# A change to a kernel

A Trainium2 kernel in Tile. Each change is traced through the code before it is run; then its result is given, and at the end why.

## The inputs

From the reference program:

~~~python
D_MODEL = 1024
BATCH = 1
SEQ = 512
DEPTH = 1
CHUNK = 64
N_MEM = 256
EPS = 1e-6
NEG_INF = -1e30
N_NORMS = 6
BRANCH_DIM = D_MODEL // 2
N_BRANCH = 3
HEAD_DIM = 64
A_Q_HEADS = BRANCH_DIM // HEAD_DIM
A_KV_HEADS = 2
A_GROUP = A_Q_HEADS // A_KV_HEADS
A_Q_DIM = A_Q_HEADS * HEAD_DIM
A_KV_DIM = A_KV_HEADS * HEAD_DIM
WINDOW = 128
WINDOW_CHUNKS = WINDOW // CHUNK
ATT_BLOCK = 128
SGU_CHUNK = 128
SGU_GROUPS = 4
SGU_DIM = BRANCH_DIM
SGU_GROUP_DIM = SGU_DIM // SGU_GROUPS
POOL_WINDOWS = (2, 4, 8, 16)
POOL_GROUPS = 4
POOL_DIM = BRANCH_DIM
POOL_GROUP_DIM = POOL_DIM // POOL_GROUPS
IN_SIZES = (A_Q_DIM, A_KV_DIM, A_KV_DIM, SGU_DIM, SGU_DIM, POOL_DIM, N_BRANCH * D_MODEL)
IN_DIM = A_Q_DIM + 2 * A_KV_DIM + 2 * SGU_DIM + POOL_DIM + N_BRANCH * D_MODEL
MEM_HEADS = 4
MEM_HEAD_DIM = 128
MEM_DIM = MEM_HEADS * MEM_HEAD_DIM
D_FF = 4 * D_MODEL
MLA_HEADS = 8
MLA_Q_RANK = 384
MLA_KV_RANK = 256
MLA_NOPE_DIM = 64
MLA_ROPE_DIM = 32
MLA_V_DIM = 64
FOX_HEADS = 8
def setup_inputs(seed=0):
    out = dict(first_inputs(seed))
    for name, value in second_inputs(seed + 1).items():
        if name != "x":
            out[name + "_2"] = value
    return out
def setup_inputs(seed=0):
    import zlib
    import numpy as np
    out = dict(_drawn_inputs(seed))
    spreads = {}
    factors = {'attn_sinks': 8.0,
     'b_ada_2': 8.0,
     'norm1_g_2': 8.0,
     'mla_qa_g_2': 8.0,
     'mla_kva_g_2': 8.0,
     'w_uq_2': 4.902,
     'mla_q_g_2': 8.0,
     'mla_k_g_2': 8.0,
     'fox_q_g_2': 8.0,
     'fox_k_g_2': 8.0,
     'b_f_2': 4.184,
     'norm2_g_2': 8.0}
    for name, (base, spread) in spreads.items():
        noise = np.random.default_rng([zlib.crc32(name.encode()), seed]).standard_normal(out[name].shape)
        drawn = base * np.exp(spread * noise) if base else spread * noise
        out[name] = __import__('jax').numpy.asarray(drawn.astype(out[name].dtype))
    for name, factor in factors.items():
        out[name] = (out[name] * factor).astype(out[name].dtype)
    return out
~~~

## The kernel

This version passes the check below. Parts that the changes do not touch are left out, as marked.

~~~python
import math
from contextlib import ExitStack
import numpy as np
import concourse.bass as bass
import concourse.tile as tile
from concourse import mybir
from concourse._compat import with_exitstack
import concourse._compat as _compat
def _warn_once_fixed(msg, *args, **kwargs):
    kwargs.pop("level", None)
    pass
_compat.warn_once_per_call_stack = _warn_once_fixed
_compat.log.warn_once_per_call_stack = _warn_once_fixed
try:
    import concourse.bass as _b
    _b.log.warn_once_per_call_stack = _warn_once_fixed
except Exception:
    pass
FT = mybir.dt.float32
FR = mybir.dt.float32r
BF = mybir.dt.bfloat16
F16 = mybir.dt.float16
I32 = mybir.dt.int32
U32 = mybir.dt.uint32
AF = mybir.ActivationFunctionType
OP = mybir.AluOpType
AX = mybir.AxisListType
PSUM = bass.MemoryType.PSUM
DRAM = bass.MemoryType.DRAM
S = 512
D = 1024
KT = 8
EPS = 1e-6
NEG = -1e30
P_LAYOUT = [
# ... lines 36 to 44 left out
P_N = _n
C_LAYOUT = [
# ... lines 47 to 54 left out
C_N = _n
# ... lines 56 to 58 left out
    def put(name, a):
        a = np.asarray(a, f)
        c[:, C_COL[name]:C_COL[name] + a.shape[1]] = a
# ... lines 62 to 82 left out
def pack_fm(w, tiles):
    k = w.shape[0] // 128
    cols = np.concatenate(tiles)
    a = w[:, cols].reshape(k, 128, len(tiles), 128)
    return np.ascontiguousarray(a.transpose(2, 1, 0, 3))
def rng_tiles(lo, hi):
    return [np.arange(i, i + 128) for i in range(lo, hi, 128)]
def col(v):
    return np.asarray(v).reshape(-1, 128).T
# ... lines 92 to 98 left out
    tiles = [np.concatenate([np.arange(j * 64, j * 64 + 64), np.arange((4 + j) * 64, (4 + j) * 64 + 64)]) for j in range(4)]
# ... lines 100 to 146 left out
    def put(name, b):
        b = np.asarray(b)
        b = b.reshape(128, -1)
        p[:, P_COL[name]:P_COL[name] + b.shape[1]] = b
# ... lines 151 to 179 left out
def tile_kernel(ctx, tc, I, out):
    nc = tc.nc
    V, A, G, T = nc.vector, nc.scalar, nc.gpsimd, nc.tensor
    per = ctx.enter_context(tc.tile_pool(name="per", bufs=1))
    dram = ctx.enter_context(tc.tile_pool(name="dram", bufs=1, space=DRAM))
# ... lines 185 to 187 left out
    def open_psum(**bufs):
        st = ExitStack()
        pl.psum = st.enter_context(tc.tile_pool(name="psum", bufs=1, space=PSUM, reuse_waits="tile"))
        pl.banks = bufs
        return st
    def ps(name, tag, shape=(128, 512)):
        return pl.psum.tile(list(shape), FT, name=name, tag=tag, bufs=pl.banks[tag])
    x = per.tile([128, KT, S], FT, name="x")
    prm = per.tile([128, P_N], FT, name="prm")
    cst = per.tile([128, C_N], FT, name="cst")
    nc.sync.dma_start(x[:, 0], I["xT"][:, 0])
    nc.sync.dma_start(prm, I["params"])
    def P(name, j=0, n=1):
        return prm[:, P_COL[name] + j:P_COL[name] + j + n]
    def C(name, j=0, n=1):
        return cst[:, C_COL[name] + j:C_COL[name] + j + n]
    ident = C("ident", 0, 128)
    one = C("one")
    def g(name, dt=FT, shape=(128, 512)):
        return pl.g.tile(list(shape), dt, name=name, tag="g")
    def small(name, n, dt=FT):
        if n <= 8:
            return pl.sm.tile([128, n], dt, name=name, tag="s", bufs=40)
        return pl.sm.tile([128, n], dt, name=name, tag="sb", bufs=6)
    def split(h, l, src, scale=None, eng=None):
        if scale is None:
            A.activation(h, src, AF.Copy)
            (eng or V).tensor_tensor(l, src, h.bitcast(FT), op=OP.subtract)
        else:
            A.activation(h, src, AF.Copy, scale=scale)
            V.scalar_tensor_tensor(l, src, scale, h.bitcast(FT), op0=OP.mult, op1=OP.subtract)
    fillers = []
    count = [0]
    def fetch(ap, n=1024, eng=None):
        r = pl.w.tile([128, 1024], FT, name="wr", tag="wr", bufs=pl.nr)
        nc.sync.dma_start(r[:, :n], ap)
        h = pl.w.tile([128, 1024], FR, name="wh", tag="wh", bufs=pl.nh)
        l = pl.w.tile([128, 1024], FR, name="wl", tag="wl", bufs=pl.nh)
        split(h[:, :n], l[:, :n], r[:, :n], eng=eng)
        count[0] += 1
        if fillers and count[0] % 3 == 0:
            fillers.pop(0)()
        return h[:, :n], l[:, :n]
    def mm3(o, pairs):
        n = len(pairs)
        for j, ((wh, wl), (xh, xl)) in enumerate(pairs):
            T.matmul(o, wh, xh, start=j == 0, stop=False)
            T.matmul(o, wh, xl, start=False, stop=False)
            T.matmul(o, wl, xh, start=False, stop=j == n - 1)
    def linear(w, X, tag="mm"):
        h, l = w if isinstance(w, tuple) else fetch(w, len(X) * 128)
        h = h.rearrange("p (k c) -> p k c", c=128)
        l = l.rearrange("p (k c) -> p k c", c=128)
        o = ps("acc", tag)
        mm3(o, [((h[:, j], l[:, j]), X[j]) for j in range(len(X))])
        return o
    def linear2(w, X):
        k = len(X)
        h, l = w if isinstance(w, tuple) else fetch(w, 2 * k * 128)
        h = h.rearrange("p (m k c) -> p m k c", m=2, k=k)
        l = l.rearrange("p (m k c) -> p m k c", m=2, k=k)
        for a in range(2):
            o = ps("acc", "mm")
            mm3(o, [((h[:, a, j], l[:, a, j]), X[j]) for j in range(k)])
            yield o
    def ss_cols(o, sq, rhs):
        for t in range(sq.shape[-1] // 128):
            T.matmul(o[:, t], sq[:, t * 128:(t + 1) * 128], rhs, start=True, stop=True)
    def rsqrt_mean(dst, src, n, inv):
        v = small("vv", n)
        V.tensor_scalar(v, src, inv, EPS, op0=OP.mult, op1=OP.add)
        G.tensor_tensor(dst, v, mhalf[:, :n], op=OP.pow)
    def bcast(r, name, tag="tp", nt=4):
        o = ps(name, tag)
        for t in range(nt):
            T.transpose(o[:, t * 128:(t + 1) * 128], r[:, t:t + 1].to_broadcast([128, 128]), ident)
        return o
    def token_rstd(sq, dim, nt=4, name="rs"):
        o = ps(name + "_p", "tp")
        ov = o[:, :nt].rearrange("p (t c) -> p t c", c=1)
        ss_cols(ov, sq, one)
        r = small(name, nt)
        rsqrt_mean(r, o[:, :nt], nt, 1.0 / dim)
        return r
    class SumSq:
        def __init__(self, width=512, tag="sq"):
            self.acc, self.width, self.tag = None, width, tag
        def add(self, src):
            if self.width == 256:
                q = pl.bd.tile([128, 256], FT, name="sq", tag=self.tag, bufs=3)
            else:
                q = g("sq")
            A.activation(q, src, AF.Square)
            if self.acc is None:
                self.acc = q
            else:
                G.tensor_tensor(self.acc, self.acc, q, op=OP.add)
    st1 = ExitStack()
    pl.sm = st1.enter_context(tc.tile_pool(name="small", bufs=1))
    pl.w = st1.enter_context(tc.tile_pool(name="weights", bufs=1))
    pl.nr, pl.nh = 3, 4
    stg1 = ExitStack()
    pl.bd = stg1.enter_context(tc.tile_pool(name="boundary", bufs=1))
    pl.g = stg1.enter_context(tc.tile_pool(name="generic", bufs=32))
    sta = ExitStack()
    adp = sta.enter_context(tc.tile_pool(name="ada", bufs=1))
    st_ps = open_psum(mm=4, sc=2, tp=2)
    ada = {}
    def ada_unit(c, k):
        def run():
            r = pl.w.tile([128, 1024], FT, name="wr", tag="wr", bufs=pl.nr)
            nc.sync.dma_start(r, I["w_ada"][k * 128:(k + 1) * 128, c * 1024:(c + 1) * 1024])
            if k == 0:
                ada[c] = adp.tile([128, 1024], FT, name="adaacc", tag="adaacc", bufs=1)
                V.tensor_scalar(ada[c], r, silc[:, 0:1], None, op0=OP.mult)
            else:
                V.scalar_tensor_tensor(ada[c], r, silc[:, k:k + 1], ada[c], op0=OP.mult, op1=OP.add)
            if k == KT - 1:
                o = ps("ada_p", "tp")
                for j in range(8):
                    T.matmul(o[:, j:j + 1], ada[c][:, j * 128:(j + 1) * 128], one, start=True, stop=True)
                V.tensor_tensor(mod[:, c * 8:(c + 1) * 8], o[:, :8], P("b_ada", c * 8, 8), op=OP.add)
        return run
    ALL = slice(0, 512)
    HALVES = (slice(0, 256), slice(256, 512))
    class Gained:
        def __init__(self, j0):
            self.j0, self.X, self.R, self.ss = j0, [], None, {}
        def take(self, k, c=ALL):
            if len(self.X) == k:
                self.X.append((g("xh", FR), g("xl", FR)))
            h, l = self.X[k]
            split(h[:, c], l[:, c], x[:, k, c], P("g_norm", self.j0 + k))
            if k == 0:
                self.ss[c.start] = SumSq(c.stop - c.start, "sq2")
            self.ss[c.start].add(x[:, k, c])
        def finish(self, c=ALL):
            n = (c.stop - c.start) // 128
            r = token_rstd(self.ss[c.start].acc, D, nt=n, name="nr")
            rp = bcast(r, "nrb", nt=n)
            if self.R is None:
                self.R = g("R")
            V.tensor_copy(self.R[:, c], rp[:, :n * 128])
            return self.R
    class Collect:
        def __init__(self, j0, c=ALL):
            self.j0, self.c, self.n = j0, c, c.stop - c.start
            self.ys, self.ss = [], SumSq(self.n)
        def take(self, o, keep):
            if keep is not o:
                A.activation(keep, o, AF.Copy)
            self.ss.add(o)
            self.ys.append(keep)
        def finish(self, then):
            r = token_rstd(self.ss.acc, D, nt=self.n // 128, name="pr")
            rp = bcast(r, "prb", nt=self.n // 128)[:, :self.n]
            for k in range(KT):
                t = g("pt_")[:, :self.n]
                V.scalar_tensor_tensor(t, self.ys[k], P("g_norm", self.j0 + k), rp, op0=OP.mult, op1=OP.mult)
                (G if k in (2, 5) else V).tensor_tensor(x[:, k, self.c], x[:, k, self.c], t, op=OP.add)
                then(k, self.c)
    def part(X, c):
        return [(h[:, c], l[:, c]) for h, l in X]
    def linears_halved(ws_, X):
        os_ = [ps("acc", "mm") for _ in ws_]
        for c in HALVES:
            for (h, l), o in zip(ws_, os_):
                h_ = h.rearrange("p (k c) -> p k c", c=128)
                l_ = l.rearrange("p (k c) -> p k c", c=128)
                mm3(o[:, c], [((h_[:, j], l_[:, j]), p) for j, p in enumerate(part(X, c))])
        return os_
    w_first = [fetch(I["w_in"][m]) for m in (10,)]
    for k in range(1, KT):
        nc.sync.dma_start(x[:, k], I["xT"][:, k])
        if k == 2:
            w_first.append(fetch(I["w_in"][11]))
    nc.sync.dma_start(cst, I["consts"])
    w_first += [fetch(I["w_in"][m]) for m in (12, 13)]
    n0 = Gained(0)
    for k in range(KT):
        n0.take(k)
    X = n0.X
    identb = per.tile([128, 128], BF, name="identb")
    V.tensor_copy(identb, ident)
    maskw = per.tile([128, 256], BF, name="maskw")
# ... lines 373 to 375 left out
    maskc = per.tile([128, 128], BF, name="maskc")
    io = per.tile([128, 128], FT, name="io")
    G.iota(io, pattern=[[1, 128]], base=0, channel_multiplier=-1, allow_small_or_imprecise_dtypes=True)
    V.tensor_scalar(maskc, io, 0.0, NEG, op0=OP.is_gt, op1=OP.mult)
    mhalf = per.tile([128, 64], FT, name="mhalf")
    G.memset(mhalf, -0.5)
    mod = per.tile([128, 48], FT, name="mod")
    silc = per.tile([128, 8], FT, name="silc")
    first_p = [linear(w, X) for w in w_first]
    R = n0.finish()
    st2 = ExitStack()
    br = st2.enter_context(tc.tile_pool(name="branches", bufs=1))
    def proj_in(m):
        return linear(I["w_in"][m], X)
    def branch_tiles():
        h = br.tile([128, 4, 512], FR, name="bh", tag="bh", bufs=2)
        l = br.tile([128, 4, 512], FR, name="bl", tag="bl", bufs=2)
        return h, l
    branch = {}
    ws = g("ws").rearrange("p (g i) -> p g i", g=4)
    nc.sync.dma_start(ws, I["w_s"])
    G.memset(ws[64:128, :, 0:64], 0.0)
    bs = g("bs").rearrange("p (g i) -> p g i", g=4)
    nc.sync.dma_start(bs, bass.AP(tensor=I["b_s"].tensor, offset=I["b_s"].offset, ap=[[0, 128], [128, 4], [1, 128]]))
    gs = g("gs")
    nc.sync.dma_start(gs, bass.AP(tensor=I["g_sgu"].tensor, offset=I["g_sgu"].offset, ap=[[0, 128], [1, 512]]))
    def gelu_in(o):
        z = g("suz")
        V.tensor_tensor(z, o, R, op=OP.mult)
        A.activation(z, z, AF.Gelu_apprx_tanh)
        return z
    sv = [gelu_in(o) for o in first_p]
    u = [gelu_in(proj_in(m)) for m in range(6, 10)]
    vn = []
    for t in range(4):
# ... lines 411 to 413 left out
        z = g("vn")
        ss = small("ss", 1)
        A.activation(z, o, AF.Square, accum_out=ss)
        r = small("rsv", 1)
        rsqrt_mean(r, ss, 1, 1.0 / 512)
        V.scalar_tensor_tensor(z, o, r, gs, op0=OP.mult, op1=OP.mult)
        vn.append(z)
    yh, yl = branch[1] = branch_tiles()
    for c in range(4):
        o = ps("sp", "sc")
        for n in range(4):
            T.matmul(o[:, n * 128:(n + 1) * 128], vn[n][:, c * 128:(c + 1) * 128], ws[:, c], start=True, stop=True)
        z = g("spz")
        V.tensor_tensor(z.rearrange("p (n i) -> p n i", n=4), o.rearrange("p (n i) -> p n i", n=4),
                        bs[:, c:c + 1].to_broadcast([128, 4, 128]), op=OP.add)
        V.tensor_tensor(z, z, u[c], op=OP.mult)
        split(yh[:, c], yl[:, c], z)
    A.activation(silc, P("c", 0, 8), AF.Tanh, scale=0.5)
    V.scalar_tensor_tensor(silc, silc, 1.0, P("c", 0, 8), op0=OP.add, op1=OP.mult)
    V.tensor_scalar(silc, silc, 0.5, None, op0=OP.mult)
    for c in range(6):
        for k in range(KT):
            fillers.append(ada_unit(c, k))
    wp = g("wp").rearrange("p (g d) -> p g d", g=4)
    nc.sync.dma_start(wp, I["w_pool"])
    yh, yl = branch[2] = branch_tiles()
    for gi, w in enumerate((2, 4, 8, 16)):
        o = proj_in(14 + gi)
        c = br.tile([128, 528], FT, name="pc", tag="pc", bufs=2)
        G.memset(c[:, :16], 0.0)
        V.tensor_tensor(c[:, 16:], o, R, op=OP.mult)
        a = c
        step, lo = 1, 0
        while step < w:
            lo += step
            b = br.tile([128, 528], FT, name="pb", tag="pb", bufs=2)
            V.tensor_tensor(b[:, lo:], a[:, lo:], a[:, lo - step:528 - step], op=OP.add)
            a = b
            step *= 2
        d = g("pd")
        V.scalar_tensor_tensor(d, a[:, 16:], 1.0 / w, c[:, 16:], op0=OP.mult, op1=OP.subtract)
        f = small("pf", 16)
        V.tensor_tensor(f, a[:, 16:32], C("poolinv", gi * 16, 16), op=OP.mult)
        V.tensor_tensor(d[:, :16], f, c[:, 16:32], op=OP.subtract)
        o = ps("po", "sc")
        T.matmul(o, wp[:, gi], d, start=True, stop=True)
        split(yh[:, gi], yl[:, gi], o, P("pool_scale", gi))
    q = []
    for m in range(5):
        o = proj_in(m)
        d = g("qk")
        V.tensor_tensor(d, o, R, op=OP.mult)
        q.append(d)
    kk = q.pop()
    o = proj_in(5)
    vf = g("vf")
    V.tensor_tensor(vf, o, R, op=OP.mult)
    vt_p = ps("vt_p", "tp")
    for t in range(4):
        T.transpose(vt_p[:, t * 128:(t + 1) * 128], vf[:, t * 128:(t + 1) * 128], ident)
    vt = g("vt")
    A.activation(vt, vt_p, AF.Copy)
    NG = 8
    gate_of = {}
    order = [(n, m) for n in (1, 2, 0) for m in range(KT)]
    merged = []
    def gate(j):
        if j >= len(order):
            return
        n, m = order[j]
        o = proj_in(18 + n * 8 + m)
        t = br.tile([128, 512], FT, name="gate", tag="gate", bufs=NG)
        V.tensor_tensor(t, o, R, op=OP.mult)
        A.activation(t, t, AF.Tanh, scale=0.5)
        gate_of[n, m] = t
    def project(i, n, mps=range(4)):
        bh, bl = branch[n]
        for mp in mps:
            for a, o in enumerate(linear2(I["w_branch"][n * 4 + mp], [(bh[:, k], bl[:, k]) for k in range(4)])):
                m = 2 * mp + a
                gt = gate_of[n, m]
                if i == 0:
                    y = g("merged")
                    V.scalar_tensor_tensor(y, gt, 1.0, o, op0=OP.add, op1=OP.mult)
                    merged.append(y)
                else:
                    V.scalar_tensor_tensor(gt, gt, 1.0, o, op0=OP.add, op1=OP.mult)
                    G.tensor_tensor(merged[m], merged[m], gt, op=OP.add)
                gate(i * 8 + m + NG)
    for j in range(NG):
        gate(j)
    project(0, 1)
    yh, yl = branch[0] = branch_tiles()
    soft = {}
    def win_scores(n, kv):
        c0 = 128 if n == 0 else 0
        rows = slice(kv * 64, kv * 64 + 64)
        out_ = []
        for pr in range(2):
            s = ps("s", "sc").rearrange("p (a k) -> p a k", a=2)
            for a in range(2):
                j = 2 * pr + a
                T.matmul(s[:, a, c0:], q[j][rows, n * 128:(n + 1) * 128],
                         kk[rows, (n - 1) * 128 + c0:(n + 1) * 128], start=True, stop=False)
                T.matmul(s[:, a, c0:], identb, maskw[:, c0:], start=False, stop=True)
            sk = P("sinks", 4 * kv + 2 * pr, 2)
            mx = small("mx", 2)
            V.reduce_max(mx, s[:, :, c0:], axis=AX.X)
            nm = small("nm", 2)
            V.scalar_tensor_tensor(nm, mx, 0.125, sk, op0=OP.mult, op1=OP.max)
            V.tensor_scalar(nm, nm, -1.0, None, op0=OP.mult)
            se = small("se", 2)
            V.tensor_tensor(se, sk, nm, op=OP.add)
            A.activation(se, se, AF.Exp)
            p = g("p").rearrange("p (a k) -> p a k", a=2)
            sm = small("sm", 2)
            for a in range(2):
                A.activation(p[:, a, c0:], s[:, a, c0:], AF.Exp, bias=nm[:, a:a + 1], scale=0.125,
                             accum_out=sm[:, a:a + 1])
            V.tensor_tensor(sm, sm, se, op=OP.add)
            V.reciprocal(sm, sm)
            for a in range(2):
                V.tensor_scalar(p[:, a, c0:], p[:, a, c0:], sm[:, a:a + 1], None, op0=OP.mult)
            out_.append(p)
        soft[n, kv] = out_
    def win_values(n):
        kbs = [1] if n == 0 else [0, 1]
        pts = {}
        for kv in range(2):
            for kb in kbs:
                pp = ps("pt_p", "tp")
                for j in range(4):
                    T.transpose(pp[:, j * 128:(j + 1) * 128], soft[n, kv][j // 2][:, j % 2, kb * 128:(kb + 1) * 128], ident)
                pts[kv, kb] = g("pt")
                if kb == 0:
                    V.tensor_copy(pts[kv, kb], pp)
                else:
                    A.activation(pts[kv, kb], pp, AF.Copy)
        o = ps("o", "tp")
        for kb in kbs:
            b = n - 1 + kb
            for kv in range(2):
                T.matmul(o[kv * 64:kv * 64 + 64], vt[:, b * 128 + kv * 64:b * 128 + kv * 64 + 64], pts[kv, kb],
                         start=kb == kbs[0], stop=kb == kbs[-1], skip_group_check=True)
        split(yh[:, :, n * 128:(n + 1) * 128], yl[:, :, n * 128:(n + 1) * 128], o.rearrange("p (j c) -> p j c", j=4))
    for n in range(4):
        win_scores(n, 0)
        win_scores(n, 1)
        project(1, 2, (n,))
        if n:
            win_values(n - 1)
    win_values(3)
    project(2, 0)
    M = []
    for m in range(KT):
        h, l = g("mh", FR), g("ml", FR)
        split(h, l, merged[m], 0.5)
        M.append((h, l))
    y1 = Collect(8)
    for m in range(KT):
        y1.take(linear(I["w_out"][m], M), g("y"))
    st2.close()
    st2 = ExitStack()
    mp_ = st2.enter_context(tc.tile_pool(name="mem", bufs=1, reuse_waits="tile"))
    mem = mp_.tile([128, KT, 256], FT, name="mem")
    nc.sync.dma_start(mem, I["memT"])
    MX = []
    mh = mp_.tile([128, KT, 256], FR, name="mh_")
    ml = mp_.tile([128, KT, 256], FR, name="ml_")
    mss = SumSq(256)
    for k in range(KT):
        split(mh[:, k], ml[:, k], mem[:, k], P("g_mem", k))
        MX.append((mh[:, k], ml[:, k]))
        mss.add(mem[:, k])
    rm = token_rstd(mss.acc, D, nt=2, name="nmr")
    rm_p = bcast(rm, "nmb", nt=2)
    Rm = mp_.tile([128, 256], FT, name="Rm")
    V.tensor_copy(Rm, rm_p[:, :256])
    mk = mp_.tile([128, 4, 256], FT, name="mk")
    mv = mp_.tile([128, 2, 512], FT, name="mv")
    n2 = Gained(16)
    y1.finish(n2.take)
    X = n2.X
    for m in range(4):
# ... lines 598 to 600 left out
        o = ps("acc", "mm")
        mm3(o[:, :256], [((h[:, j], l[:, j]), MX[j]) for j in range(KT)])
        V.tensor_tensor(mk[:, m], o[:, :256], Rm, op=OP.mult)
    ov = [ps("acc", "mm"), ps("acc", "mm")]
    for kp in range(4):
# ... lines 606 to 608 left out
        for t in range(2):
            tk = slice(t * 128, (t + 1) * 128)
            for a in range(2):
                k = 2 * kp + a
                T.matmul(ov[t], mh[:, k, tk], h[:, a], start=k == 0, stop=False)
                T.matmul(ov[t], ml[:, k, tk], h[:, a], start=False, stop=False)
                T.matmul(ov[t], mh[:, k, tk], l[:, a], start=False, stop=k == KT - 1)
    for t in range(2):
        A.activation(mv[:, t], ov[t], AF.Copy, scale=rm[:, t:t + 1])
    R = n2.finish()
    sc_m = 1.0 / math.sqrt(128)
    OM = []
    qms, pms = {}, {}
    def mem_query(hd):
        o = linear(I["w_q_mem"][hd], X)
        qms[hd] = g("qm")
        V.tensor_tensor(qms[hd], o, R, op=OP.mult)
    def mem_scores(hd):
        p = pms[hd] = mp_.tile([128, 4, 256], FT, name="pm", tag="pm", bufs=2)
        for tp in range(2):
            sm = small("smm", 2)
            nm = small("nmm", 2)
            s = ps("sm_", "sc").rearrange("p (a k) -> p a k", a=2)
            for a in range(2):
                t = 2 * tp + a
                T.matmul(s[:, a], qms[hd][:, t * 128:(t + 1) * 128], mk[:, hd], start=True, stop=True)
            V.reduce_max(nm, s, axis=AX.X)
            V.tensor_scalar(nm, nm, -sc_m, None, op0=OP.mult)
            for a in range(2):
                t = 2 * tp + a
                A.activation(p[:, t], s[:, a], AF.Exp, bias=nm[:, a:a + 1], scale=sc_m, accum_out=sm[:, a:a + 1])
            V.reciprocal(sm, sm)
            for a in range(2):
                t = 2 * tp + a
                V.tensor_scalar(p[:, t], p[:, t], sm[:, a:a + 1], None, op0=OP.mult)
    def mem_values(hd):
        p = pms[hd]
        pts = []
        for kb in range(2):
# ... lines 648 to 653 left out
            else:
                A.activation(pt, pp, AF.Copy)
            pts.append(pt)
        o = ps("om", "tp")
        for kb in range(2):
            T.matmul(o, mv[:, kb, hd * 128:(hd + 1) * 128], pts[kb], start=kb == 0, stop=kb == 1)
        h, l = g("omh", FR), g("oml", FR)
        split(h, l, o)
        OM.append((h, l))
    mem_query(0)
    mem_query(1)
# ... lines 665 to 670 left out
    mem_values(3)
    ys = [g("y") for _ in range(KT)]
    n4 = Gained(32)
    for c in HALVES:
        y3 = Collect(24, c)
        m = 0
        for mp in range(4):
            h, l = fetch(I["w_o_mem"][mp])
            h = h.rearrange("p (m k c) -> p m k c", m=2, k=4)
            l = l.rearrange("p (m k c) -> p m k c", m=2, k=4)
            for a in range(2):
                o = ps("acc", "mm")
                mm3(o[:, c], [((h[:, a, j], l[:, a, j]), p) for j, p in enumerate(part(OM, c))])
                y3.take(o[:, c], ys[m][:, c])
                m += 1
# ... lines 686 to 688 left out
        R = n4.finish(c)
    X = n4.X
# ... lines 691 to 693 left out
    tab = st3.enter_context(tc.tile_pool(name="tables", bufs=1, reuse_waits="tile", side="right"))
    st2 = ExitStack()
    ff = st2.enter_context(tc.tile_pool(name="ffn", bufs=1, reuse_waits="tile"))
    yacc = ff.tile([128, KT, 512], FT, name="yacc")
    MAGIC = 12582912.0
    tabs = {}
    def trig(posf, invf):
        ang = g("ang")
        V.tensor_scalar(ang, posf, invf, None, op0=OP.mult)
        kq = g("kq")
        V.tensor_scalar(kq, ang, 1.0 / (2.0 * math.pi), MAGIC, op0=OP.mult, op1=OP.add)
        V.tensor_scalar(kq, kq, MAGIC, None, op0=OP.subtract)
        c1 = 6.28125
        c2 = float(np.float32(round((2.0 * math.pi - c1) * 2 ** 20) / 2 ** 20))
# ... lines 708 to 712 left out
        A.activation(sn, ang, AF.Sin)
        A.activation(cs, ang, AF.Sin, scale=0.5)
        A.activation(cs, cs, AF.Square)
        V.tensor_scalar(cs, cs, -2.0, 1.0, op0=OP.mult, op1=OP.add)
        return sn, cs
    def table(sn, cs, a, b, sgn, more, name):
        bc = small("bc", 1)
        V.tensor_tensor(bc, b, sgn, op=OP.mult)
        ac = a
        if more is not None:
            ac = small("ac", 1)
            V.tensor_tensor(ac, a, more, op=OP.mult)
        t = tab.tile([128, 512], FT, name=name, tag=name)
        V.tensor_scalar(t, cs, ac, None, op0=OP.mult)
        V.scalar_tensor_tensor(t, sn, bc, t, op0=OP.mult, op1=OP.add)
        tabs[name] = t
    def rotary_tables():
        posi = g("posi", I32)
        nc.sync.dma_start(posi, bass.AP(tensor=I["pos"].tensor, offset=I["pos"].offset, ap=[[0, 128], [1, 512]]))
        posf = g("posf")
        V.tensor_copy(posf, posi)
        sn, cs = trig(posf, C("invf_e"))
        table(sn, cs, P("qa_e"), P("qb_e"), C("sgn_e"), P("ka_e"), "tq_e")
        sn, cs = trig(posf, C("invf_o"))
        table(sn, cs, P("qa_o"), P("qb_o"), C("sgn_o"), P("ka_o"), "tq_o")
        table(sn, cs, P("kpa"), P("kpb"), C("sgn_o"), None, "tk")
    for gr in range(4):
        U = []
        for m in range(8):
            j = gr * 8 + m
            o = first_p[j] if j < len(first_p) else linear(I["w_up"][j], X)
            z = g("uz")
            V.scalar_tensor_tensor(z, o, 0.0, R, op0=OP.max, op1=OP.mult)
            G.tensor_tensor(z, z, z, op=OP.mult)
            h = ff.tile([128, 512], FR, name="uh", tag="uh", bufs=10)
            l = ff.tile([128, 512], FR, name="ul", tag="ul", bufs=10)
            split(h, l, z)
            U.append((h, l))
        if gr == 3:
            break
        for m in range(KT):
            o = linear(I["w_down"][gr * 8 + m], U)
            if gr == 0:
# ... lines 756 to 760 left out
        if gr == 2:
            while fillers:
                fillers.pop(0)()
    class Modulated:
        def __init__(self, gname, sh, scl):
            self.g1 = small("g1", 8)
            self.sh = sh
            V.scalar_tensor_tensor(self.g1, mod[:, scl * 8:scl * 8 + 8], 1.0, P(gname, 0, 8), op0=OP.add, op1=OP.mult)
            self.X, self.ss = [], {}
        def take(self, k, c=ALL):
            if k == 0:
                self.ss[c.start] = SumSq(c.stop - c.start, "sq2")
            self.ss[c.start].add(x[:, k, c])
        def finish(self, c=ALL):
# ... lines 775 to 777 left out
            for k in range(KT):
                if len(self.X) == k:
                    self.X.append(pl.X())
                t = pl.bd.tile([128, 256], FT, name="mt", tag="mt", bufs=3)
# ... lines 782 to 802 left out
    X = m1.X
# ... lines 804 to 807 left out
    at = st2.enter_context(tc.tile_pool(name="attn", bufs=1, reuse_waits="tile"))
    def low_rank(ws_, gname, dim, name):
# ... lines 810 to 816 left out
        r = at.tile([128, 4], FT, name=name + "r", tag=name + "r")
# ... lines 818 to 836 left out
    krot = at.tile([128, 512], FT, name="krot")
# ... lines 838 to 846 left out
    for m in range(4):
        o = ps("acc", "mm")
        mm3(o, [((h[:, m, k], l[:, m, k]), CKV[k]) for k in range(2)])
        zz = at.tile([128, 512], FT, name="kn", tag="kn", bufs=4)
        V.tensor_tensor(zz, o, Rckv, op=OP.mult)
# ... lines 852 to 859 left out
    rk = at.tile([128, 32], FT, name="rk", tag="rk")
# ... lines 861 to 864 left out
    vmla = at.tile([128, 4, 512], FT, name="vmla")
# ... lines 866 to 871 left out
    rf = at.tile([128, 64], FT, name="rf", tag="rf")
# ... lines 873 to 882 left out
    vfox = at.tile([128, 4, 512], FT, name="vfox")
# ... lines 884 to 891 left out
    selb = at.tile([24, 8], BF, name="selb")
    fc = at.tile([24, 512], BF, name="fc", tag="fc")
    nfc = at.tile([24, 512], BF, name="nfc", tag="nfc")
# ... lines 895 to 906 left out
        A.activation(e, e, AF.Exp, scale=-1.0)
        V.tensor_scalar(d, e, 2.0, None, op0=OP.add)
        V.reciprocal(d, d)
        V.tensor_tensor(e, e, d, op=OP.mult)
        V.tensor_tensor(d, e, e, op=OP.mult)
# ... lines 912 to 914 left out
        V.scalar_tensor_tensor(pz, pz, 1.0, e, op0=OP.add, op1=OP.mult)
        V.tensor_scalar(z, z, 0.0, None, op0=OP.min)
# ... lines 917 to 932 left out
    SEG = [0, 128, 384, 768]
    PSEG = [0, 512, 896, 1152]
    ATT = {}
    def scores(i, score, rq):
        bankC, bankA, bankB = ps("sC", "sc"), ps("sA", "sc"), ps("sB", "sc")
        s = [bankA[:, 0:128], bankB[:, 0:256], bankA[:, 128:512], bankC[:, 0:512]]
        p = at.tile([128, 1280], FT, name="ap", tag="ap", bufs=3)
# ... lines 940 to 958 left out
    def values(j, vt_, o):
        pts = []
        for a in range(2):
            p = ATT.pop(2 * j + a)
            pt = at.tile([128, 1280], FT, name="apt", tag="apt", bufs=2)
# ... lines 964 to 986 left out
    def fox_norm(zt, c0, gain, name):
        o = ps("fb_p", "tp")
        rx = g("rx")
        A.activation(rx.rearrange("p (t c) -> p t c", c=64), rf[:, c0:c0 + 8, None].to_broadcast([128, 8, 64]), AF.Copy)
        for t in range(4):
            T.transpose(o[:, t * 128:(t + 1) * 128], rx[:, t * 128:(t + 1) * 128], ident)
        y = g(name)
        if gain is None:
            V.tensor_tensor(y, zt, o, op=OP.mult)
        else:
            V.scalar_tensor_tensor(y, zt, gain, o, op0=OP.mult, op1=OP.mult)
        return y
# ... lines 999 to 1022 left out
        V.tensor_tensor(v, v, rcq, op=OP.mult)
# ... lines 1024 to 1028 left out
        lo, hi = slice(0, 64), slice(64, 128)
        nr, rr = (hi, lo) if a else (lo, hi)
        V.tensor_tensor(kh[nr], kn[j][nr], kb_p[nr], op=OP.mult)
        V.tensor_tensor(kh[rr], krot[rr], kb_p[rr], op=OP.mult)
# ... lines 1033 to 1036 left out
            def score(dst, t):
                T.matmul(dst, qn[:, t * 128:(t + 1) * 128], kn_[:, :(t + 1) * 128], start=True, stop=False)
# ... lines 1039 to 1041 left out
            def score(dst, t):
                n = (t + 1) * 128
                T.matmul(dst, qn[rows, t * 128:(t + 1) * 128], kn_[rows, :n], start=True, stop=False)
                one_hd = selb[:, hd:hd + 1]
                T.matmul(dst, one_hd.to_broadcast([24, 128]), nfc[:, :n], start=False, stop=False)
                T.matmul(dst, fc[:, t * 128:(t + 1) * 128], one_hd.to_broadcast([24, n]), start=False, stop=False)
        scores(i, score, rq)
    O = []
    def pair_values(j):
        o = ps("o2", "mm")
        values(j, vmla if j < 4 else vfox, o)
        h, l = g("oh", FR), g("ol", FR)
        split(h, l, o)
        O.append((h, l))
# ... lines 1056 to 1068 left out
    hx = hs.enter_context(tc.tile_pool(name="h2", bufs=1, reuse_waits="tile", side="right"))
    pl.X = lambda: (hx.tile([128, 512], FR, name="hh", tag="hh", bufs=8),
                    hx.tile([128, 512], FR, name="hl", tag="hl", bufs=8))
# ... lines 1072 to 1084 left out
    X = m2.X
# ... lines 1086 to 1088 left out
    NT, ND = 128, 384
    DENSE = slice(NT, 512)
    stg1 = ExitStack()
    pl.g = stg1.enter_context(tc.tile_pool(name="generic2", bufs=4, reuse_waits="tile"))
    sp = stg1.enter_context(tc.tile_pool(name="sparse", bufs=1, reuse_waits="tile"))
    st_ps = open_psum(mm=3, sc=3, tp=2)
    XD = part(X, DENSE)
    LATE = 40
    AHEAD = [e for e in range(128) if e % 4 < 2]
    NB = len(AHEAD)
    xd = dram.tile([128, KT, S], FT, name="xd")
    nc.sync.dma_start(xd, x)
    Gd = dram.tile([32, 128, 12, 4, 32], FT, name="Gd")
    stash = dram.tile([NB, 128, ND], FT, name="stash")
    def up(w, dst):
        h, l = w
        h = h.rearrange("p (k c) -> p k c", c=128)
        l = l.rearrange("p (k c) -> p k c", c=128)
        o = ps("acc", "mm")[:, :ND]
        mm3(o, [((h[:, j], l[:, j]), XD[j]) for j in range(KT)])
        A.activation(dst, o, AF.Gelu_apprx_tanh)
    def ua():
        return pl.g.tile([128, ND], FT, name="ua", tag="ua")
    st2 = ExitStack()
    rt = st2.enter_context(tc.tile_pool(name="route", bufs=1, reuse_waits="tile"))
    st4 = ExitStack()
    rs = st4.enter_context(tc.tile_pool(name="scores", bufs=1, reuse_waits="tile", side="right"))
    iota = C("iota", 0, 128)
    iota4 = rt.tile([128, 128, 4], F16, name="iota4")
    V.tensor_copy(iota4, iota[:, :, None].to_broadcast([128, 128, 4]))
    iotar = rt.tile([128, 16, 16], BF, name="iotar")
    V.tensor_copy(iotar, iota[:, :16, None].to_broadcast([128, 16, 16]))
    BIGN = -3.0e38
    v16s = [rt.tile([128, 16, 16], FT, name="v16", tag="v16", bufs=4) for _ in range(4)]
    i16s = [rt.tile([128, 16, 16], U32, name="i16", tag="i16", bufs=4) for _ in range(4)]
    for b in range(4):
        QP = []
        for m in range(b * 4, b * 4 + 4):
            o = first_p[m] if m < 3 else linear(I["w_pq"][m], X)
            z = rs.tile([128, 512], FT, name="qp", tag="qp", bufs=8)
            A.activation(z, o, AF.Copy)
            QP.append(z)
        skT = rs.tile([128, 4, 128], FT, name="skT", tag="skT", bufs=2)
        nc.sync.dma_start(skT, I["skT"][:, b * 4:b * 4 + 4])
        for tt in range(4):
            v16, i16 = v16s[tt], i16s[tt]
            o = ps("scp", "sc")
            sc = rs.tile([128, 4, 128], FT, name="scr", tag="scr", bufs=2)
# ... lines 1137 to 1147 left out
    htok = sp.tile([128, 1024], FT, name="htok")
# ... lines 1149 to 1156 left out
    urow, vrow = (sp.tile([128, 128], I32, name=n) for n in ("urow", "vrow"))
    sgate, sdot = (sp.tile([128, 128], FT, name=n) for n in ("sgate", "sdot"))
    ysp = sp.tile([128, 1024], FT, name="ysp")
    v_rows = I["peer_v"].rearrange("a b d -> (a b) d")
    def row_of(table, rows, k):
        r = sp.tile([128, 1024], FT, name="row", tag="row", bufs=NROW)
        G.indirect_dma_start(out=r, out_offset=None, in_=table,
                             in_offset=bass.IndirectOffsetOnAxis(ap=rows[:, k:k + 1], axis=0))
        return r
    def sparse_dot(k, r):
        V.scalar_tensor_tensor(r, r, 1.0, htok, op0=OP.mult, op1=OP.mult, accum_out=sdot[:, k:k + 1])
    def sparse_weight(h):
        c = slice(h * 16, h * 16 + 16)
        A.activation(sdot[:, c], sdot[:, c], AF.Gelu_apprx_tanh)
        V.tensor_tensor(sgate[:, c], sgate[:, c], sdot[:, c], op=OP.mult)
    def sparse_add(k, r):
        if k == 0:
            V.tensor_scalar(ysp, r, sgate[:, 0:1], None, op0=OP.mult)
        else:
            V.scalar_tensor_tensor(ysp, r, sgate[:, k:k + 1], ysp, op0=OP.mult, op1=OP.add)
    NROW, LAG = 4, 3
# ... lines 1178 to 1197 left out
    rg = st4.enter_context(tc.tile_pool(name="gates", bufs=1, reuse_waits="tile", side="right"))
    for tt in range(4):
        v16, i16 = v16s[tt], i16s[tt]
        ib = rt.tile([128, 16, 16], BF, name="ib", tag="ib", bufs=1)
# ... lines 1202 to 1204 left out
        cand = rt.tile([128, 8, 80], FT, name="cand", tag="cand", bufs=1)
# ... lines 1206 to 1210 left out
        ts_ = rt.tile([128, 8, 16], FT, name="ts_", tag="ts_", bufs=1)
        pi = rt.tile([128, 8, 16], U32, name="pi", tag="pi", bufs=1)
# ... lines 1213 to 1218 left out
        def small3(name, dt=FT):
            return rt.tile([128, 128], dt, name=name, tag=name, bufs=1)
        pf, fl, w8, jj, ii = (small3(n) for n in ("pf", "fl", "w8", "jj", "ii"))
        V.tensor_copy(pf, pi.rearrange("p h k -> p (h k)"))
        V.tensor_scalar(fl, pf, 0.125, 1.4375, op0=OP.mult, op1=OP.subtract)
        V.tensor_scalar(fl, fl, MAGIC, MAGIC, op0=OP.add, op1=OP.subtract)
        V.tensor_scalar(w8, pf, 72.0, 0.0, op0=OP.subtract, op1=OP.max)
        V.scalar_tensor_tensor(ii, fl, 0.0, w8, op0=OP.max, op1=OP.add)
        V.scalar_tensor_tensor(jj, fl, -8.0, pf, op0=OP.mult, op1=OP.add)
        V.scalar_tensor_tensor(jj, jj, 8.0, w8, op0=OP.subtract, op1=OP.subtract)
        V.tensor_scalar(fl, pf, 8.0, 8.0, op0=OP.is_ge, op1=OP.mult)
        V.tensor_tensor(jj, jj, fl, op=OP.add)
        V.tensor_scalar(fl, pf, 16.0, 8.0, op0=OP.is_ge, op1=OP.mult)
        V.tensor_tensor(jj, jj, fl, op=OP.subtract)
        iv = ib.rearrange("p (h s) k -> p h s k", s=2)
        E = []
        for side, rank in ((0, ii), (1, jj)):
# ... lines 1236 to 1238 left out
            oh = rt.tile([128, 8, 16, 16], BF, name="oh", tag="oh", bufs=1)
# ... lines 1240 to 1251 left out
        V.reduce_sum(sm, exv, axis=AX.X)
# ... lines 1253 to 1263 left out
        et = rt.tile([128, 2, 128], F16, name="et", tag="et", bufs=2)
        A.activation(et, tp_[:, :256].rearrange("p (a t) -> p a t", a=2), AF.Copy)
        gsc = rt.tile([128, 128], FT, name="gsc", tag="gsc", bufs=2)
        gh, gl = (rt.tile([128, 128], F16, name=n, tag=n, bufs=2) for n in ("gh", "gl"))
        V.tensor_scalar(gsc, tp_[:, 256:384], 16384.0, None, op0=OP.mult)
        V.tensor_copy(gh, gsc)
        V.tensor_tensor(gl, gsc, gh, op=OP.subtract)
        B8 = [128, 2, 128, 4]
        def by_token(v, t):
            return v[:, t:t + 8].rearrange("p (g t) -> p g t", t=4)[:, :, None, :].to_broadcast(B8)
        for bl in range(4):
            stg = rg.tile([128, 128, 32], FT, name="stg", tag="stg", bufs=2)
            for t8 in range(4):
                t = bl * 32 + t8 * 8
                o1, o2, o3 = (rg.tile(B8, F16, name=n, tag=n, bufs=2) for n in ("oh1", "oh2", "oh3"))
# ... lines 1279 to 1306 left out
    ex_ = st2.enter_context(tc.tile_pool(name="experts", bufs=1, reuse_waits="tile"))
    st_ps = open_psum(mm=2, sc=2, keep=4)
    KEEP = (0, 2, 4, 6)
    acc = {m: ex_.tile([128, ND], FT, name="acc%d" % m) for m in range(KT) if m not in KEEP}
    kept = {m: ps("kept", "keep")[:, :ND] for m in KEEP}
    def leave(m, y, c):
        xr = x[:, m, c]
        V.scalar_tensor_tensor(xr, y, mod[:, 40 + m:41 + m], xr, op0=OP.mult, op1=OP.add)
        nc.sync.dma_start(out[:, m, c], xr)
    def sparse_out():
        for m in range(KT):
            o = ps("yt_p", "sc")[:, :NT]
            T.transpose(o, ysp[:, m * 128:(m + 1) * 128], ident)
            leave(m, o, slice(0, NT))
    Gs, As, Ws, VVs, ups = {}, {}, {}, {}, {}
    def gates_load(gr):
        Gs[gr] = ex_.tile([128, 12, 4, 32], FT, name="Gt", tag="Gt", bufs=2)
        nc.sync.dma_start(Gs[gr], Gd[gr])
        for j in range(4):
            if gr * 4 + j in AHEAD:
                As[gr, j] = ua()
                nc.sync.dma_start(As[gr, j], stash[AHEAD.index(gr * 4 + j)])
    def up_load(gr, j):
        ups[gr, j] = fetch(I["peer_u"][gr * 4 + j], eng=G)
    def up_now(gr, j):
        As[gr, j] = ua()
        up(ups.pop((gr, j)), As[gr, j])
    def weigh(gr, j):
        a = As.pop((gr, j))
        V.tensor_tensor(a.rearrange("p (b t) -> p b t", t=32), a.rearrange("p (b t) -> p b t", t=32),
                        Gs[gr][:, :, j], op=OP.mult)
        h = ex_.tile([128, ND], FR, name="ah", tag="ah", bufs=8)
        l = ex_.tile([128, ND], FR, name="al", tag="al", bufs=8)
        split(h, l, a)
        Ws[gr, j] = (h, l)
    def down_load(gr, half, jj, eng=None):
        e2 = gr * 4 + 2 * jj
        n = 2 * half + jj
        r = x[:, 2 * n:2 * n + 2].rearrange("p a c -> p (a c)")
        nc.sync.dma_start(r.rearrange("p (e c) -> p e c", e=2),
                          I["peer_v"][e2:e2 + 2, :, half * 512:half * 512 + 512].rearrange("e p c -> p e c"))
        h = ex_.tile([128, 1024], FR, name="vh", tag="vh", bufs=4)
        l = ex_.tile([128, 1024], FR, name="vl", tag="vl", bufs=4)
        split(h, l, r, eng=eng)
        VVs[gr, half, jj] = (h, l)
    def down(gr, m):
        keep = m in KEEP
        o = kept[m] if keep else ps("po", "sc")[:, :ND]
# ... lines 1355 to 1364 left out
    def collect(gr, m, o):
        if m in KEEP:
            if gr == 31:
                leave(m, o, DENSE)
        elif gr == 0:
            A.activation(acc[m], o, AF.Copy)
        else:
            V.tensor_tensor(acc[m], o, acc[m], op=OP.add)
            if gr == 31:
                leave(m, acc[m], DENSE)
    UP, UPL, WEIGH = {1: 2, 3: 3}, {5: 2, 7: 3}, {0: 0, 1: 1, 3: 2, 5: 3}
    DL1, DL0, DPOOL = {1: 0, 2: 1}, {5: 0, 6: 1}, (2,)
    BACK = {0: (0, 1), 3: (2, 3)}
    DOTS = (1, 2, 1, 2, 1, 0, 0, 1)
# ... lines 1379 to 1419 left out
def kernel(**inputs):
# ... lines 1421 to 1426 left out
    I = {n[3:-5]: nc.dram_tensor(n, a.shape, _mybir.dt.from_np(a.dtype), kind="ExternalInput").ap()
         for n, a in arrays.items()}
    out = nc.dram_tensor("out_0_dram", (128, KT, S), FT, kind="ExternalOutput").ap()
# ... lines 1430 to 1435 left out
~~~

## The check

Each version is built for the chip and then run in the instruction-level simulator with its race detector on. The run must end, and the outputs must be finite and agree with the reference within bounds. A version can fail by a data race, a semaphore race, a deadlock, NaN or inf, wrong values, a read of memory that it has not written, or a refusal by the build. The simulator fills memory that was never written with NaN and refuses most reads of bytes that still belong to an earlier tile. Tile gives a tile its slot at its first write; tiles of one tag take their slots in the order in which the code first writes them, while other ready work may be reordered; a deadlock over slots is found when the kernel is built. The race detector takes semaphore waits and drains, with what follows from them, as order. Queue order serves between TensorE's matmuls and transposes, except in the row-tile case below; on another engine it does not order a compute instruction's write after an earlier compute instruction's read, whatever the distance. It also counts as data races, when nothing orders them, two engines on one PSUM bank and 32-partition quadrant, reads included; two matmuls from different row tiles of one tiling mode into one bank and quadrant; and two Pool instructions in which different Q7 cores both read or both write the same 16 partitions, the cores being counted from each operand's start partition. A wait on an engine's compute instruction covers its earlier compute instructions. Most reads of SBUF or PSUM bytes last written under another tensor's name are refused, padding included.

## Change 1, to the kernel above

~~~diff
--- before.py
+++ after.py
@@ -473,36 +473,6 @@
         T.transpose(vt_p[:, t * 128:(t + 1) * 128], vf[:, t * 128:(t + 1) * 128], ident)
     vt = g("vt")
     A.activation(vt, vt_p, AF.Copy)
-    NG = 8
-    gate_of = {}
-    order = [(n, m) for n in (1, 2, 0) for m in range(KT)]
-    merged = []
-    def gate(j):
-        if j >= len(order):
-            return
-        n, m = order[j]
-        o = proj_in(18 + n * 8 + m)
-        t = br.tile([128, 512], FT, name="gate", tag="gate", bufs=NG)
-        V.tensor_tensor(t, o, R, op=OP.mult)
-        A.activation(t, t, AF.Tanh, scale=0.5)
-        gate_of[n, m] = t
-    def project(i, n, mps=range(4)):
-        bh, bl = branch[n]
-        for mp in mps:
-            for a, o in enumerate(linear2(I["w_branch"][n * 4 + mp], [(bh[:, k], bl[:, k]) for k in range(4)])):
-                m = 2 * mp + a
-                gt = gate_of[n, m]
-                if i == 0:
-                    y = g("merged")
-                    V.scalar_tensor_tensor(y, gt, 1.0, o, op0=OP.add, op1=OP.mult)
-                    merged.append(y)
-                else:
-                    V.scalar_tensor_tensor(gt, gt, 1.0, o, op0=OP.add, op1=OP.mult)
-                    G.tensor_tensor(merged[m], merged[m], gt, op=OP.add)
-                gate(i * 8 + m + NG)
-    for j in range(NG):
-        gate(j)
-    project(0, 1)
     yh, yl = branch[0] = branch_tiles()
     soft = {}
     def win_scores(n, kv):
@@ -559,10 +529,40 @@
     for n in range(4):
         win_scores(n, 0)
         win_scores(n, 1)
-        project(1, 2, (n,))
         if n:
             win_values(n - 1)
     win_values(3)
+    NG = 8
+    gate_of = {}
+    order = [(n, m) for n in (1, 2, 0) for m in range(KT)]
+    merged = []
+    def gate(j):
+        if j >= len(order):
+            return
+        n, m = order[j]
+        o = proj_in(18 + n * 8 + m)
+        t = br.tile([128, 512], FT, name="gate", tag="gate", bufs=NG)
+        V.tensor_tensor(t, o, R, op=OP.mult)
+        A.activation(t, t, AF.Tanh, scale=0.5)
+        gate_of[n, m] = t
+    def project(i, n):
+        bh, bl = branch[n]
+        for mp in range(4):
+            for a, o in enumerate(linear2(I["w_branch"][n * 4 + mp], [(bh[:, k], bl[:, k]) for k in range(4)])):
+                m = 2 * mp + a
+                gt = gate_of[n, m]
+                if i == 0:
+                    y = g("merged")
+                    V.scalar_tensor_tensor(y, gt, 1.0, o, op0=OP.add, op1=OP.mult)
+                    merged.append(y)
+                else:
+                    V.scalar_tensor_tensor(gt, gt, 1.0, o, op0=OP.add, op1=OP.mult)
+                    G.tensor_tensor(merged[m], merged[m], gt, op=OP.add)
+                gate(i * 8 + m + NG)
+    for j in range(NG):
+        gate(j)
+    project(0, 1)
+    project(1, 2)
     project(2, 0)
     M = []
     for m in range(KT):
~~~

### Trace

1. Diff in order.
 - Hunk 1 removes the `NG`, `gate` and `project` definitions, eight `gate(j)` calls and `project(0, 1)` from before `branch[0] = branch_tiles()`. It touches tags `gate`, `g` (merged), `wr`/`wh`/`wl`, PSUM `mm`, and reads `bh`/`bl`.
 - Hunk 2a drops `project(1, 2, (n,))` from the window loop.
 - Hunk 2b puts the definitions, the gates, `project(0, 1)` and an unsplit `project(1, 2)` after `win_values(3)`. Shapes and weight indices are unchanged.

2. Indices and values. `project(i, n)` loops `mp` over 0..3, so m covers 0..7 as before. `gate(i * 8 + m + NG)` gives j = 8..15 for i=0, 16..23 for i=1, and returns at j >= 24 for i=2. `order` still starts with branch 1, then 2, then 0, so every `gate_of` entry is made before its use. Python names are fine too: `win_scores` and `win_values` use neither `gate_of` nor `merged`. The arithmetic is unaffected.

3. Space for `g` (32 slots) in the windows. Held: X 16, R 1, q 4, kk 1, vt 1 = 23. Softmax tiles of two values of n add 8, giving 31. For n=0, the first `pt` makes 30, after transposes that retire two `p` tiles. For n=1, kb=0 of kv=0 makes 32; the kb=1 transposes then finish two `p` tiles, so the next fits. The old code has 31 with merged and still needs `p` tiles. That resolves because `project(1, 2, ...)` and gates 16..23 first-write no `g` tile, can go ahead, and so release X. Tag `g` alone does not choke here.

4. Slots of the branch tiles. `h = br.tile([128, 4, 512], FR, name="bh", tag="bh", bufs=2)`, and the same for `bl`. The SGU writes `branch[1]` and the pool branch writes `branch[2]`, so both slots are taken. `branch[0]` takes its slot at its first write, the `split(yh[:, :, n * 128:...], ...)` in `win_values(0)`. Which reads must end before a slot comes free? For `branch[1]`, the matmuls of `project(0, 1)`; for `branch[2]`, those of `project(1, 2)`. Formerly `project(0, 1)` stood before that write. Now both stand after all four `win_values`.

5. Can `project(0, 1)` be reordered ahead of the blocked split? Its matmuls need weights, an `mm` bank and `branch[1]`, none of it from `branch[0]`. So later code order alone is not a cycle; the other tags have to be followed.

6. Tag `tp`, two banks. In `win_values(0)`, `o = ps("o", "tp")` is read only by the blocked split, so o(0) keeps one bank. `win_values(1)` passes its four `pp` tiles through the other bank, each released by its copy, and o(1) then takes that bank. Its split is blocked as well: its target is the same `branch[0]`. `win_values(2)` needs a `pp` bank and none is free. Hence its four `pt` tiles, and those of n=3, are never written. If banks were taken in strict rotation, the stop would come sooner.

7. Tag `g` order. `y = g("merged")` in `project(0, 1)` is first written after those `pt` tiles in code order. Tiles of one tag are first written in that order, so merged[0] has to wait for `pt` of n=2. Could the matmuls of all eight m still run without merged? The `acc` outputs use `mm`, four banks, and each is released only by `V.scalar_tensor_tensor(y, gt, 1.0, o, ...)`, which writes merged. At most m=0..3 get a bank; m=4..7 get none. `branch[1]` is therefore never fully read.

8. The other exit, `branch[2]`: `project(1, 2)` needs `mm` banks later in that same tag's order, and adds into `merged[m]`, which is unwritten. It cannot finish either. The loop is closed: split of `branch[0]` waits for `project(0, 1)`; that waits for `mm`; `mm` waits for merged; merged waits for `pt` of n=2; that waits for `tp`; `tp` waits for the split.

9. Remaining places, briefly. Filler `ada_p` tiles also use `tp`; those popped in the moved projections come behind the window tiles, so they bring no relief. The gates add 8 `gate` tiles within NG=8. PSUM reads stay on Vector and Scalar; the Pool add into `merged[m]` has SBUF operands only, which respects the Trainium skill's PSUM page, where GpSimd cannot access PSUM. No new operand form appears.

10. Weighing. Values, space and operand rules close. The slot cycle of steps 4 to 8 holds on every schedule that keeps tag order, whichever branch slot is sought, and involves no left-out line. The forecast is a deadlock over slots, found while the kernel is built.

Verdict before the run: it deadlocks (chance of passing: 3 in 100).

### Result

The version deadlocked.

~~~text
DeadlockException: Deadlock detected!
Tile bh_969 (needed by I-1156, InstActivation from kernel.py::214) is waiting for a slot of tag 'bh' (without tag= or offset=, a tile's tag is its name) of pool 'branches' (bufs=2); all of that tag's slots are held by bh_510, bh_557.
Tile pt_p_1361 (needed by I-1362, InstMatmult from kernel.py::516) is waiting for a slot of tag 'tp' of pool 'psum' (bufs=2); all of that tag's slots are held by o_1153, o_1270.
Tile gate_1764 (needed by I-1765, InstTensorTensor from kernel.py::545) is waiting for a slot of tag 'gate' (without tag= or offset=, a tile's tag is its name) of pool 'branches' (bufs=8); all of that tag's slots are held by gate_1462, gate_1496, gate_1533, gate_1567, gate_1601, gate_1638, gate_1672, gate_1706.
Tile adaacc_1941 (needed by I-1942, InstTensorScalarPtr from kernel.py::302) is waiting for a slot of tag 'adaacc' (without tag= or offset=, a tile's tag is its name) of pool 'ada' (bufs=1); all of that tag's slots are held by adaacc_567.
Tile acc_1835 (needed by I-1836, InstMatmult from kernel.py::234) is waiting for a slot of tag 'mm' of pool 'psum' (bufs=4); all of that tag's slots are held by acc_1718, acc_1739, acc_1767, acc_1788.
Tile wh_1960 (needed by I-1962, InstActivation from kernel.py::214) is waiting for a slot of tag 'wh' (without tag= or offset=, a tile's tag is its name) of pool 'weights' (bufs=4); all of that tag's slots are held by wh_1818, wh_1852, wh_1901, wh_1935.
Tile wr_2041 (needed by I-2042, InstDMACopy from kernel.py::223) is waiting for a slot of tag 'wr' (without tag= or offset=, a tile's tag is its name) of pool 'weights' (bufs=3); all of that tag's slots are held by wr_1939, wr_1958, wr_2007.
If the tiles on a line above must be live at the same time, raise bufs= for their tag or give some of them another tag.
  line 1430, in kernel: with _tile.TileContext(nc) as tc:
~~~

## Why change 1 failed

Another version passed the same check. Against the failing version:

~~~diff
--- before.py
+++ after.py
@@ -434,30 +434,6 @@
     for c in range(6):
         for k in range(KT):
             fillers.append(ada_unit(c, k))
-    wp = g("wp").rearrange("p (g d) -> p g d", g=4)
-    nc.sync.dma_start(wp, I["w_pool"])
-    yh, yl = branch[2] = branch_tiles()
-    for gi, w in enumerate((2, 4, 8, 16)):
-        o = proj_in(14 + gi)
-        c = br.tile([128, 528], FT, name="pc", tag="pc", bufs=2)
-        G.memset(c[:, :16], 0.0)
-        V.tensor_tensor(c[:, 16:], o, R, op=OP.mult)
-        a = c
-        step, lo = 1, 0
-        while step < w:
-            lo += step
-            b = br.tile([128, 528], FT, name="pb", tag="pb", bufs=2)
-            V.tensor_tensor(b[:, lo:], a[:, lo:], a[:, lo - step:528 - step], op=OP.add)
-            a = b
-            step *= 2
-        d = g("pd")
-        V.scalar_tensor_tensor(d, a[:, 16:], 1.0 / w, c[:, 16:], op0=OP.mult, op1=OP.subtract)
-        f = small("pf", 16)
-        V.tensor_tensor(f, a[:, 16:32], C("poolinv", gi * 16, 16), op=OP.mult)
-        V.tensor_tensor(d[:, :16], f, c[:, 16:32], op=OP.subtract)
-        o = ps("po", "sc")
-        T.matmul(o, wp[:, gi], d, start=True, stop=True)
-        split(yh[:, gi], yl[:, gi], o, P("pool_scale", gi))
     q = []
     for m in range(5):
         o = proj_in(m)
@@ -534,7 +510,7 @@
     win_values(3)
     NG = 8
     gate_of = {}
-    order = [(n, m) for n in (1, 2, 0) for m in range(KT)]
+    order = [(n, m) for n in (1, 0, 2) for m in range(KT)]
     merged = []
     def gate(j):
         if j >= len(order):
@@ -562,8 +538,32 @@
     for j in range(NG):
         gate(j)
     project(0, 1)
-    project(1, 2)
-    project(2, 0)
+    wp = g("wp").rearrange("p (g d) -> p g d", g=4)
+    nc.sync.dma_start(wp, I["w_pool"])
+    yh, yl = branch[2] = branch_tiles()
+    for gi, w in enumerate((2, 4, 8, 16)):
+        o = proj_in(14 + gi)
+        c = br.tile([128, 528], FT, name="pc", tag="pc", bufs=2)
+        G.memset(c[:, :16], 0.0)
+        V.tensor_tensor(c[:, 16:], o, R, op=OP.mult)
+        a = c
+        step, lo = 1, 0
+        while step < w:
+            lo += step
+            b = br.tile([128, 528], FT, name="pb", tag="pb", bufs=2)
+            V.tensor_tensor(b[:, lo:], a[:, lo:], a[:, lo - step:528 - step], op=OP.add)
+            a = b
+            step *= 2
+        d = g("pd")
+        V.scalar_tensor_tensor(d, a[:, 16:], 1.0 / w, c[:, 16:], op0=OP.mult, op1=OP.subtract)
+        f = small("pf", 16)
+        V.tensor_tensor(f, a[:, 16:32], C("poolinv", gi * 16, 16), op=OP.mult)
+        V.tensor_tensor(d[:, :16], f, c[:, 16:32], op=OP.subtract)
+        o = ps("po", "sc")
+        T.matmul(o, wp[:, gi], d, start=True, stop=True)
+        split(yh[:, gi], yl[:, gi], o, P("pool_scale", gi))
+    project(1, 0)
+    project(2, 2)
     M = []
     for m in range(KT):
         h, l = g("mh", FR), g("ml", FR)
~~~

The change puts every reader that could free a `bh` slot behind `branch[0]`'s first write. `branch_tiles()` gives `bh` two slots, held by `bh_510` and `bh_557`, the tiles of `branch[1]` and `branch[2]`. `bh_969` is `branch[0]`, first written by the `split` in `win_values(0)`, I-1156. That split is also the only reader of `o_1153`; `o_1270`, of the next window, is stuck likewise, so both `tp` banks are held and `pt_p_1361` waits.

The later `pt` tiles are therefore never written. `y = g("merged")` shares tag `g` and must be first written after them (likely this order, since the message does not list `g`). Without `merged`, nothing reads the `acc` banks or retires a gate: `acc_1718`, `acc_1739`, `acc_1767`, `acc_1788` fill `mm`, `gate_1764` finds eight held, and `project(0, 1)` never finishes reading `branch[1]`.

In the passing kernel, `project(0, 1)` stood before `branch[0]`'s tiles. The repair moves the pool branch behind `project(0, 1)`, so `branch[0]` takes the second slot, and sets `order` and the projections to 1, 0, 2. That cures the cycle. The deciding rule, first writes in code order per tag, is the check's; the slot counts come from the code and the message.

On a chip. The build stops while the instructions are being ordered, so no program exists and nothing reaches a chip.

The trace in hindsight. The forecast was right and reached the real cause; steps 4 to 8 decided it, with step 7 the link through tag `g`.

Step 7 is too loose in "At most m=0..3 get a bank", which holds only as an upper bound: each m is followed by `gate(i * 8 + m + NG)`, which takes an `mm` bank too. By the spacing of the ids, the four held are m=0, gate 8, m=1, gate 9, so only m=0 and 1 get one.

Step 9 is false in "The gates add 8 `gate` tiles within NG=8": 24 gates are made on 8 slots, and `gate_1764`, the ninth, waits.

Step 6's doubt over rotation is settled: `o_1270` did get a bank. Step 3 counts correctly.

To carry over. When a block that reads a tile is moved behind the first write of a later tile of the same tag, count that tag's slots, then check whether the moved readers need other tags whose order or banks wait on that write.
